# A change to a kernel

A Trainium2 kernel in raw Bass. Each change is traced through the code before it is run; then its result is given, and at the end why.

## The inputs

From the reference program:

~~~python
D_MODEL = 1024
BATCH = 1
SEQ = 256
DEPTH = 2
GRID_W = 64
CTX_LEN = 256
NORM_EPS = 1e-6
ROPE_THETA = 10000.0
Q_BLOCK = 128
GDN_HEADS = 8
GDN_DK = 64
GDN_DV = 64
GDN_CONV = 5
GDN_CHUNK = 64
GDN_QK_W = GDN_HEADS * GDN_DK
GDN_V_W = GDN_HEADS * GDN_DV
MLA_HEADS = 8
MLA_NOPE = 64
MLA_ROPE = 32
MLA_V = 64
MLA_Q_LORA = 256
MLA_KV_LORA = 128
NA_HEADS = 8
NA_DIM = 64
NA_WIN_H = 8
NA_WIN_W = 16
NA_W = NA_HEADS * NA_DIM
GQA_HEADS = 8
GQA_KV_HEADS = 2
GQA_DIM = 64
D_FF = -(-(8 * D_MODEL) // (3 * 256)) * 256
EVEN_SPLITS = (2 * GDN_QK_W + GDN_V_W, GDN_V_W, 2 * GDN_HEADS, 2 * GDN_HEADS, MLA_Q_LORA, MLA_KV_LORA, MLA_ROPE)
ODD_SPLITS = (NA_W, NA_W, NA_W, GQA_HEADS * GQA_DIM, GQA_KV_HEADS * GQA_DIM, GQA_KV_HEADS * GQA_DIM)
IN_EVEN = sum(EVEN_SPLITS)
IN_ODD = sum(ODD_SPLITS)
MIX_EVEN = GDN_V_W + MLA_HEADS * MLA_V
MIX_ODD = NA_W + GQA_HEADS * GQA_DIM
N_EVEN = (DEPTH + 1) // 2
N_ODD = DEPTH // 2
HEAD_DIM = 64
ATTN_WIDTH = D_MODEL // 2
KV_HEADS = 2
def setup_inputs(seed=0):
    out = dict(first_inputs(seed))
    for name, value in second_inputs(seed + 1).items():
        if name != "x":
            out[name + "_2"] = value
    return out
def setup_inputs(seed=0):
    import zlib
    import numpy as np
    out = dict(_drawn_inputs(seed))
    spreads = {}
    factors = {'mla_q_norm': 4.703,
     'mla_kv_norm': 2.98,
     'na_rpb': 12.351,
     'gqa_q_norm': 4.458,
     'gqa_k_norm': 4.477,
     'conv_ln_b_2': 4.665,
     'gdn_out_norm': 2.921}
    for name, (base, spread) in spreads.items():
        noise = np.random.default_rng([zlib.crc32(name.encode()), seed]).standard_normal(out[name].shape)
        drawn = base * np.exp(spread * noise) if base else spread * noise
        out[name] = jnp.asarray(drawn.astype(out[name].dtype))
    for name, factor in factors.items():
        out[name] = (out[name] * factor).astype(out[name].dtype)
    return out
~~~

## The kernel

This version passes the check below. Parts that the changes do not touch are left out, as marked.

~~~python
from contextlib import ExitStack
from dataclasses import dataclass
import concourse.bass as bass
from concourse import mybir
import numpy as np
F32 = mybir.dt.float32
I32 = mybir.dt.int32
ALU = mybir.AluOpType
ACT = mybir.ActivationFunctionType
AX = mybir.AxisListType.X
P = 128
D = 1024
KT = D // P
S = 256
T2 = 2 * S
GRID = 64
FF = 2816
# ... lines 18 to 38 left out
def pack_tiles(w, tiles, rows=None):
# ... lines 40 to 179 left out
    at, out = 0, {}
# ... lines 181 to 209 left out
    def __init__(self, sem):
        self.sem, self.n = sem, 0
    def reserve(self, k):
        b = self.n
        self.n += k
        return b
def need(eng, deps):
    for sig, count in deps:
        if count > 0:
            eng.wait_ge(sig.sem, count)
class Plan:
    ENGINES = ("sync", "gpsimd", "scalar", "vector", "tensor")
    def __init__(self, nc, ctx, const_at, vector_at, n_blocks):
        self.nc, self.ctx, self.const_at, self.vector_at = nc, ctx, const_at, vector_at
        self.n_chunks = -(-n_blocks // CB)
        self.programs = []
        self.counters = {}
        self.free = 0
        self.const = self.sbuf("constants", sum(n for _, n in const_at.values()))
        self.vec = self.sbuf("vector_params", sum(n for _, n in vector_at.values()))
        self.ring = self.sbuf("weight_ring", RING * CB * P).rearrange("p (r n) -> p r n", r=RING)
        self.psum = ctx.enter_context(nc.psum_tensor("banks", [P, 8, 512], F32))
        self.chunk_arrived = [self.counter(f"chunk_arrived_{i}") for i in range(RING)]
        self.taken = 0
        self.seen_chunk = -1
        self.last_use = {}
        self.steps = {"vector": self.counter("vector_order"), "scalar": self.counter("scalar_order"), "gpsimd": self.counter("gpsimd_order")}
    def sbuf(self, name, n, dt=F32):
        return self.ctx.enter_context(self.nc.sbuf_tensor(name, [P, n], dt))[:, :]
    def counter(self, name):
        if name not in self.counters:
            self.counters[name] = Counter(self.ctx.enter_context(self.nc.semaphore(name)))
        return self.counters[name]
    def c(self, name):
        at, n = self.const_at[name]
        return self.const[:, at:at + n]
    def v(self, name):
        at, n = self.vector_at[name]
        return self.vec[:, at:at + n]
    def bank(self, n, width=512):
        return self.psum[:, n, 0:width]
    def next_blocks(self, n, done):
        first = self.taken
# ... lines 253 to 266 left out
        for _ in range(n):
            pe.matmul(self.bank(bank, 2 * P), self.c("ident"), self.const[:, 0:2 * P], start=True, stop=True)
    def add(self, **programs):
        self.programs.append(programs)
# ... lines 271 to 278 left out
def matmul_stage(K, n_m, n_k, rhs, T, evac, deps, who=None, k_ready=None, rows=None, banks=(0, 1, 2, 3), squares=False):
    who = who or (lambda m: "scalar")
    made, out = K.counter("products"), {e: K.counter(f"taken_out_by_{e}") for e in ("scalar", "vector")}
    b = made.reserve(n_m)
    after = []
# ... lines 284 to 286 left out
    first = [K.next_blocks(n_k, (made, b + m + 1)) for m in range(n_m)]
# ... lines 288 to 326 left out
    K.add(tensor=tensor, scalar=taker("scalar"), vector=sum_squares if squares else taker("vector"))
# ... lines 328 to 333 left out
def token_stage(K, n_k, width, lhs, n_t, evac, deps, banks=(0, 1, 2, 3)):
    made, out = K.counter("products"), K.counter("taken_out_by_scalar")
    b, e = made.reserve(1), out.reserve(n_t)
    n = -(-width // P)
    first = K.next_blocks(n_k * n, (made, b + 1))
# ... lines 339 to 349 left out
    K.add(tensor=tensor, scalar=scalar)
# ... lines 351 to 353 left out
    counts = {"squared": n, "summed": n, "rooted": 1, "row_inverses": 1, "spread_inverses": 1, "applied": n_apply}
    sg = {c: K.counter(c) for c in counts}
    at = {c: sg[c].reserve(x) for c, x in counts.items()}
    square = K.square.rearrange("p i (j n) -> p (i j) n", n=S)
    n_square = square.shape[1]
    total, root, inverse = K.psum[:, 1:5:3, 0], K.token_root[:, 0:nt], K.token_inverse[:, 0:nt]
# ... lines 360 to 365 left out
                act.wait_ge(sg["summed"].sem, at["summed"] + i - n_square + 1)
            act.activation(square[:, i % n_square], src, ACT.Square).then_inc(sg["squared"].sem, 1)
        act.wait_ge(sg["summed"].sem, at["summed"] + n)
        act.activation(root, total, ACT.Sqrt, bias=K.c("eps"), scale=1.0 / D).then_inc(sg["rooted"].sem, 1)
    def tensor(pe):
        for i in range(n):
            pe.wait_ge(sg["squared"].sem, at["squared"] + i + 1)
            for t in range(nt):
                mm = pe.matmul(K.psum[:, 1 + 3 * t, 0:P], square[:, i % n_square, t * P:t * P + P], K.c("ones"), start=(i == 0), stop=(i == n - 1))
            mm.then_inc(sg["summed"].sem, 1)
        K.keep_busy(pe, 5, 1)
        pe.wait_ge(sg["row_inverses"].sem, at["row_inverses"] + 1)
        for t in range(nt):
            mm = pe.transpose(K.bank(spread_bank)[:, t * P:t * P + P], inverse[:, t:t + 1].to_broadcast([P, P]), K.c("ident"))
        mm.then_inc(sg["spread_inverses"].sem, 1)
    def vector(dve):
        dve.wait_ge(sg["rooted"].sem, at["rooted"] + 1)
        dve.reciprocal(inverse, root).then_inc(sg["row_inverses"].sem, 1)
        dve.wait_ge(sg["spread_inverses"].sem, at["spread_inverses"] + 1)
        apply(dve, K.bank(spread_bank, S), lambda ins: ins.then_inc(sg["applied"].sem, 1))
    K.add(scalar=scalar, tensor=tensor, vector=vector)
    return sg["applied"], at["applied"], [(sg["applied"], at["applied"] + n_apply)]
def token_norm(K, sums, T, apply, deps):
    summed, rooted, inverted, spread, applied = (K.counter(n) for n in ("summed", "rooted", "row_inverses", "spread_inverses", "applied"))
    su, ro, iv, sp, ap = summed.reserve(1), rooted.reserve(1), inverted.reserve(1), spread.reserve(1), applied.reserve(KT)
    nt = T // P
    total, root, inverse = K.psum[:, 4, 0:nt], K.token_root[:, 0:nt], K.token_inverse[:, 0:nt]
    def scalar(act):
        act.wait_ge(summed.sem, su + 1)
        act.activation(root, total, ACT.Sqrt, bias=K.c("eps"), scale=1.0 / D).then_inc(rooted.sem, 1)
# ... lines 396 to 409 left out
    K.add(scalar=scalar, tensor=tensor, vector=vector)
    return applied, ap, [(applied, ap + KT)]
def root_table(K):
    K.add(scalar=lambda act: act.activation(K.spare, K.c("eps"), ACT.Sqrt))
def modulated_norm(K, h, T, lo, gain, shift, out, deps, src_ready=None, beside=None, spread_bank=4):
# ... lines 415 to 423 left out
    applied, ap, ready = row_norm(K, [h[:, k, lo:lo + T] for k in range(KT)], apply, deps, KT, src_ready, spread_bank)
# ... lines 425 to 435 left out
    K.add(scalar=scalar)
# ... lines 437 to 451 left out
    applied, ap, ready = token_norm(K, K.sums[:, 0:T], T, apply, deps)
    return ready, lambda k: [(applied, ap + k + 1)]
class Modulation:
    def __init__(self, K, layer, n, silu, mod, product_bank, turned_bank, row=None, split=None, first_bank=None):
        self.K, self.layer, self.n, self.silu, self.mod = K, layer, n, silu, mod
        self.banks, self.split, self.first_bank = (product_bank, turned_bank), split or KT, first_bank
        self.sig = [K.counter(x) for x in ("mod_product", "mod_kept", "mod_turned", "mod_added")]
        self.at = [x.reserve(m) for x, m in zip(self.sig, (KT, 2 if split else 1, 1, 1))]
        self.first = []
        if not split:
            self.reserve(0, KT)
        self.row = K.root[:, self.at[1] % 2, :] if row is None else row
    def reserve(self, lo, hi):
        for k in range(lo, hi):
            self.first.append(self.K.next_blocks(16, (self.sig[0], self.at[0] + k + 1)))
# ... lines 467 to 477 left out
    def product(self, pe, lo=0, hi=KT):
        if lo == 0:
            need(pe, self.K.silu_ready)
        for k in range(lo, hi):
            for j in range(4):
                self.K.arrived(pe, self.first[k] + 4 * j)
                o = self.K.psum[32 * j:32 * j + 32, self.first_bank if k < self.split < KT else self.banks[0], :]
                mm = pe.matmul(o, self.silu[:, k, :], self.K.block(self.first[k] + 4 * j, 4), start=(k in (0, self.split)), stop=(k in (self.split - 1, KT - 1)))
            mm.then_inc(self.sig[0].sem, 1)
    def keep(self, act):
        if self.at[2] >= 2:
            act.wait_ge(self.sig[2].sem, self.at[2] - 1)
        need(act, self.after(0))
        act.activation(self.row, self.K.bank(self.banks[0]), ACT.Copy).then_inc(self.sig[1].sem, 1)
# ... lines 492 to 501 left out
    def add(self, dve):
        need(dve, self.after(2))
        bias = self.K.v("b_mod").rearrange("p (l n j m) -> p l n j m", l=2, n=3, j=4)[:, self.layer, self.n]
        two = self.K.bank(self.banks[1]).rearrange("p (m j c x) -> p j m c x", m=4, j=4, c=2)[:, :, :, :, 0]
        out = self.mod[:, self.layer, 16 * self.n:16 * self.n + 16, :].rearrange("p (j m) c -> p j m c", j=4)
        dve.tensor_tensor(out=out, in0=two, in1=bc(bias, 3, 2), op=ALU.add).then_inc(self.sig[3].sem, 1)
def first_norm(K, h, piece, gains, gain, shift, out, tokens_ready, constants_ready, rest_of_constants):
    by_scalar, by_vector = (1, 3, 5), (0, 2, 4, 6, 7)
    counts = {"squared": KT, "n_paired": KT // 2, "summed": 1, "rooted": 1, "row_inverses": 1, "spread_inverses": 1, "n_unit": KT, "n_gains": 1,
              "n_by_scalar": len(by_scalar), "n_by_vector": len(by_vector)}
    sg = {n: K.counter(n) for n in counts}
    at = {n: sg[n].reserve(c) for n, c in counts.items()}
    nt = T2 // P
    total, root, inverse = K.psum[:, 0:nt, 0], K.token_root[:, 0:nt], K.token_inverse[:, 0:nt]
# ... lines 516 to 528 left out
        mm.then_inc(sg["summed"].sem, 1)
        piece.product(pe, 3, 5)
        pe.wait_ge(sg["row_inverses"].sem, at["row_inverses"] + 1)
        for t in range(nt):
            mm = pe.transpose(K.bank(5)[:, t * P:t * P + P], inverse[:, t:t + 1].to_broadcast([P, P]), K.c("ident"))
        mm.then_inc(sg["spread_inverses"].sem, 1)
# ... lines 535 to 543 left out
            act.activation(out[:, k, :], h[:, k, :], ACT.Square).then_inc(sg["squared"].sem, 1)
        act.wait_ge(sg["summed"].sem, at["summed"] + 1)
        act.activation(root, total, ACT.Sqrt, bias=K.c("eps"), scale=1.0 / D).then_inc(sg["rooted"].sem, 1)
# ... lines 547 to 556 left out
            dve.wait_ge(sg["squared"].sem, at["squared"] + 2 * m + 2)
            dve.tensor_tensor(out=out[:, 2 * m, :], in0=out[:, 2 * m, :], in1=out[:, 2 * m + 1, :], op=ALU.add).then_inc(sg["n_paired"].sem, 1)
        dve.wait_ge(sg["rooted"].sem, at["rooted"] + 1)
        dve.reciprocal(inverse, root).then_inc(sg["row_inverses"].sem, 1)
        dve.wait_ge(sg["spread_inverses"].sem, at["spread_inverses"] + 1)
# ... lines 562 to 572 left out
    K.add(tensor=tensor, scalar=scalar, vector=vector)
# ... lines 574 to 583 left out
    K.add(vector=vector)
# ... lines 585 to 593 left out
def attention_stage(K, rounds, outs, deps, buf, beside=None):
# ... lines 595 to 597 left out
    sg = {x: K.counter(x) for x in names}
    at = {x: sg[x].reserve(c) for x, c in names.items()}
    by = [i % 4 == 3 for i in range(n)]
    kept = [K.counter("turned_out_by_scalar"), K.counter("turned_out_by_vector")]
    kept_at = [kept[v].reserve(1) + 1 for v in by]
    prob, probT, small, spread = buf
    maximum, total, inverse = small[:, 0:4], small[:, 4:8], small[:, 8:12]
# ... lines 605 to 735 left out
class TokenProjection:
# ... lines 737 to 760 left out
    def hit(self, name, i):
        return (self.sg[name], self.at[name] + i)
# ... lines 763 to 793 left out
    def product(self, pe, p, i):
        K, n = self.K, self.n
        if i in (1, 2, 4):
            need(pe, self.k_ready(2 * p + (i != 1)))
            left = {1: self.a11, 2: self.a12, 4: self.a22}[i][:, p]
        else:
            g = [lo <= p < hi for lo, hi in self.groups].index(True)
            need(pe, [self.hit("f_tokens", g + 1)])
            left = self.a21[:, p] if i == 7 else self.s[g][{5: 0, 6: 1, 3: 2}[i]][:, p - self.groups[g][0]]
        right = {1: (0, 0), 2: (1, 0), 3: (1, 1)}.get(i)
        if right:
            K.arrived(pe, self.begin[p])
            b = self.weights(p, *right)
        else:
            need(pe, [self.hit("f_weights", p + 1)])
            b = self.t[p % 2][{5: 0, 6: 1, 7: 2, 4: 3}[i]]
        return pe.matmul(self.bank[i], left, b, start=(p == 0), stop=(p == n - 1))
# ... lines 811 to 863 left out
    def combine(self, dve):
# ... lines 865 to 880 left out
        dve.tensor_scalar(partial, sums[:, 0:4:3], 1.0 / D, EPS, ALU.mult, ALU.add).then_inc(sg["summed"].sem, 1)
        need(dve, [self.final(3)])
        add(1, 1, 3).then_inc(sg["f_quarters"].sem, 1)
    def scale(self, dve):
        sg, y = self.sg, self.y
        root, inverse = self.K.token_root[:, 0:2], self.K.token_inverse[:, 0:2]
        for half in (1, 0):
            iv = inverse[:, half:half + 1]
            need(dve, [self.hit("rooted", 2 - half)])
            dve.reciprocal(iv, root[:, half:half + 1]).then_inc(sg["row_inverses"].sem, 1)
            need(dve, [self.hit("row_inverses", 2 - half)])
            for q in (2, 3) if half else (0,):
                dve.tensor_scalar(y[:, q], y[:, q], iv, None, ALU.mult).then_inc(sg["taken_out_by_vector"].sem, 1)
    def residual(self, dve, h, gain, tiles):
        lo = self.half * S
        for k in tiles:
            need(dve, [self.hit("turned", k // 2 * 2 + 2)])
            x = h[:, k, lo:lo + S]
            dve.scalar_tensor_tensor(out=x, in0=self.tile(k), scalar=gain(k, self.half), in1=x, op0=ALU.mult, op1=ALU.add).then_inc(self.sg["applied"].sem, 1)
# ... lines 900 to 919 left out
class ContextKeys:
    def __init__(self, K, u, gk, gv):
        self.K, self.u, self.gk, self.gv = K, u, gk, gv
        self.made = K.counter("products")
        self.at = self.made.reserve(2)
        self.first = K.next_blocks(2 * KT, (self.made, self.at + 2))
# ... lines 926 to 979 left out
class WideOut:
    def __init__(self, K, R, mix, piece):
        self.K, self.piece, self.u = K, piece, R.u.rearrange("p (k n) -> p k n", k=KT)
        area = Area(R.arena[:, 0:14848])
        weight_sums = [[area.get(512) for _ in range(4)] for _ in range(2)]
        groups = [(0, 2), (2, 4)]
        first, second = (by_group([area.get(4, P) for _ in range(3)], groups) for _ in range(2))
        banks = {1: 0, 2: 1, 3: 2, 4: 4, 5: 5, 6: 6, 7: 7}
        common = dict(banks=banks, weight_sums=weight_sums, k_ready=lambda k: [], groups=groups)
        ys = [R.y[:, 2048 * i:2048 * i + 2048].rearrange("p (q n) -> p q n", q=4) for i in range(2)]
        steps = {0: (0, 2), 3: (2, 4)}
        self.a = TokenProjection(K, mix[:, :, 0:S], KT, first, y=ys[0], half=0, turned=(3, 3, 3, 3), behind=lambda p: piece.reserve(*steps.get(p, (0, 0))), **common)
        free = self.a.final(4)
        self.b = TokenProjection(K, mix[:, :, S:], KT, second, y=ys[1], half=1, ahead=2, turned=(5, 7, 3, 2), sets_free=[free, free], **common)
        piece.reserve(4, KT)
        self.squares = R.y[:, 0:2048].rearrange("p (k n) -> p k n", k=KT)
    def shift(self, act, tiles):
        for k in tiles:
            need(act, [(self.unit, self.unit_at + k + 1)])
            act.activation(self.u[:, k, 0:S], self.u[:, k, 0:S], ACT.Identity, bias=self.next_shift(k, 0)).then_inc(self.shifted.sem, 1)
    def run(self, h, gain, next_gain, next_shift, attention_done):
        K, a, b, u, piece = self.K, self.a, self.b, self.u, self.piece
        a.reserve_tail()
        counts = {"squared": KT, "summed": 1, "rooted": 1, "n_unit": KT, "shifted": KT}
# ... lines 1004 to 1008 left out
        root, inverse = K.root[:, 0, 0:S], K.inverse[:, 0, 0:S]
        def tensor(pe):
# ... lines 1011 to 1045 left out
            def sums(pe):
                for k in range(KT):
                    need(pe, [hit("squared", k + 1)])
                    mm = pe.matmul(K.bank(3, S), K.c("ones"), self.squares[:, k], start=(k == 0), stop=(k == KT - 1))
                mm.then_inc(sg["summed"].sem, 1)
# ... lines 1051 to 1055 left out
        def scalar(act):
# ... lines 1057 to 1061 left out
            for k in range(KT):
                act.activation(self.squares[:, k], h[:, k, 0:S], ACT.Square).then_inc(sg["squared"].sem, 1)
            b.take_first(act)
            need(act, [hit("summed", 1)])
            act.activation(root, K.bank(3, S), ACT.Sqrt, bias=K.c("eps"), scale=1.0 / D).then_inc(sg["rooted"].sem, 1)
# ... lines 1067 to 1104 left out
class WideDown:
    GROUPS = [(0, 4), (4, 8), (8, 11)]
    def __init__(self, K, R, wide, hidden, n_k, weight_sums, quarters):
# ... lines 1108 to 1110 left out
        first, second = ([m.get(4, P) for _ in range(3)] for _ in range(2))
# ... lines 1112 to 1124 left out
    def run(self, h, gain, next_gain, next_shift, banks_free, keys):
        K, a, b, u, n = self.K, self.a, self.b, self.u, self.a.n
        a.reserve_tail()
        counts = {"squared": KT, "summed": 1, "rooted": 1, "applied": KT, "shifted": KT}
# ... lines 1129 to 1132 left out
        root, inverse = K.root[:, 0, 0:S], K.inverse[:, 0, 0:S]
        banks = {1: [a.hit("f_first", 1)], 2: [a.hit("f_quarters", 1)], 3: [a.hit("f_quarters", 4)]}
        def tensor(pe):
# ... lines 1136 to 1146 left out
            mm.then_inc(sg["summed"].sem, 1)
# ... lines 1148 to 1152 left out
        def scalar(act):
            a.norm(act)
            need(act, [a.hit("applied", KT)])
            for k in range(KT):
                act.activation(self.squares[:, k], h[:, k, 0:S], ACT.Square).then_inc(sg["squared"].sem, 1)
            need(act, [hit("summed", 1)])
            act.activation(root, K.bank(3, S), ACT.Sqrt, bias=K.c("eps"), scale=1.0 / D).then_inc(sg["rooted"].sem, 1)
            for k in range(KT):
                need(act, [hit("applied", k + 1)])
                act.activation(u[:, k, 0:S], u[:, k, 0:S], ACT.Identity, bias=next_shift(k, 0)).then_inc(sg["shifted"].sem, 1)
            b.norm(act)
        def vector(dve):
# ... lines 1165 to 1182 left out
            for k in range(KT):
                dve.scalar_tensor_tensor(out=u[:, k, 0:S], in0=h[:, k, 0:S], scalar=next_gain(k, 0), in1=inverse, op0=ALU.mult, op1=ALU.mult).then_inc(sg["applied"].sem, 1)
# ... lines 1185 to 1191 left out
class QuarterPairs:
    H = KT // 2
    def __init__(self, K, u, n_pairs, token_sums, sums, quarters, first_out):
        self.K, self.u, self.n, self.n_groups = K, u, n_pairs, n_pairs // 2
        self.t, self.s, self.z, self.p1 = token_sums, sums, quarters, first_out
        counts = {"f_weights": n_pairs, "f_tokens": 4, "f_products": n_pairs, "f_first": self.n_groups, "f_quarters": self.n_groups, "f_gate": self.n_groups, "f_hidden": self.n_groups}
        self.sg = {c: K.counter(c) for c in counts}
        self.at = {c: self.sg[c].reserve(x) for c, x in counts.items()}
        self.begin = K.taken
        assert self.begin % CB == 0
        for p in range(n_pairs):
            K.next_blocks(CB, (self.sg["f_products"], self.at["f_products"] + p + 1))
    def hit(self, name, i):
        return (self.sg[name], self.at[name] + i)
    def quarter(self, p, i):
        return self.K.block(self.begin + CB * p + self.H * i, self.H)
    def outs(self, g):
        first = 4 * ((self.n_groups - 1 - g) % 2)
        b = [self.K.bank(first + i).rearrange("p (i n) -> p i n", i=2) for i in range(4)]
        return {1: b[0][:, 0], 2: b[1][:, 0], 6: b[1][:, 1], 7: b[2][:, 0], 5: b[2][:, 1], 3: b[3][:, 0], 4: b[3][:, 1], "2,6": b[1], "3,4": b[3]}
    def banks_free(self):
        before, last = self.hit("f_quarters", self.n_groups - 1), self.hit("f_quarters", self.n_groups)
# ... lines 1214 to 1233 left out
    def add_tokens(self, dve, k_ready):
        H, u, added = self.H, self.u, self.sg["f_tokens"]
        t1, t2, t3, t4 = self.t
        need(dve, k_ready(KT - 1))
# ... lines 1238 to 1243 left out
    def product(self, pe, p, i, k_ready=None):
# ... lines 1245 to 1251 left out
            a = self.s[p % 2][{5: 0, 6: 1, 7: 2, 3: 3}[i]]
        else:
            K.arrived(pe, self.begin + CB * p)
            a = self.quarter(p, left)
        right, o = self.right(i), self.outs(g)[i][:, x * P:x * P + P]
        for k in range(H):
            if k_ready:
# ... lines 1259 to 1265 stand in the diff
        self.product(pe, 1, 2)
        self.product(pe, 0, 3)
        for i in (7, 5, 6):
            self.product(pe, 0, i)
        self.product(pe, 0, 4).then_inc(self.sg["f_products"].sem, 1)
# ... lines 1271 to 1281 stand in the diff
        need(act, [self.hit("f_products", 2 * g + 2)])
        if g:
            need(act, [self.hit("f_quarters", g)])
        act.activation(self.p1, self.outs(g)[1], ACT.Copy).then_inc(self.sg["f_first"].sem, 1)
    def combine(self, dve, g):
        step, o, z = self.K.in_turn(dve, "vector"), self.outs(g), self.z
        need(dve, [self.hit("f_first", g + 1)])
        if g:
            need(dve, [self.hit("f_gate", g)])
            need(dve, [self.hit("f_hidden", g)])
        step(dve.tensor_tensor(out=z[:, 0:5:4], in0=bc(self.p1, 1, 2), in1=o["2,6"], op=ALU.add))
        step(dve.tensor_tensor(out=z[:, 5], in0=z[:, 4], in1=o[7], op=ALU.add))
        step(dve.tensor_tensor(out=z[:, 1:4:2], in0=z[:, 4:6], in1=bc(o[5], 1, 2), op=ALU.add))
        dve.tensor_tensor(out=z[:, 1:3], in0=z[:, 1:6:4], in1=o["3,4"], op=ALU.add).then_inc(self.sg["f_quarters"].sem, 1)
def gated_pairs(K, made, hidden, token_sums, y, k_ready, meanwhile):
    n = FF // P // 2
    groups = [(lo, min(lo + 4, n)) for lo in range(0, n, 4)]
    down = TokenProjection(K, hidden, FF // P, by_group(token_sums, groups), made.s, y, lambda k: [made.hit("f_hidden", k // 2 + 1)], groups, ahead=2, sets_free=made.sets_free())
    tiles = lambda g: hidden[:, 2 * g:2 * g + 2, :].rearrange("p f n -> p (f n)").rearrange("p (q n) -> p q n", q=4)
    part = lambda x: made.z[:, 0:4, x * P:x * P + P]
    def scalar(act):
        for g in range(n):
            made.take_first(act, g)
            need(act, [made.hit("f_quarters", g + 1)])
# ... lines 1306 to 1308 left out
    def vector(dve):
        made.add_tokens(dve, k_ready)
        made.add_weights(dve, 1)
        for g in range(n):
# ... lines 1313 to 1317 left out
            dve.tensor_tensor(out=tiles(g), in0=tiles(g), in1=part(1), op=ALU.mult).then_inc(made.sg["f_hidden"].sem, 1)
            if g == 2:
                meanwhile["vector"](dve)
            if g in (4, 8):
                down.add_tokens(dve, g // 4 - 1)
            if g == n - 2:
                down.add_weights(dve, 0)
        down.add_weights(dve, 1)
# ... lines 1326 to 1351 stand in the diff
            if g == n - 2:
# ... lines 1353 to 1359 stand in the diff
    def __init__(self, K, u, n_f, hidden, token_sums, sums, quarters, first_out):
        self.K, self.u, self.n = K, u, n_f
        self.hidden, self.t, self.s, self.z, self.p1 = hidden, token_sums, sums, quarters, first_out
        counts = {"f_weights": n_f, "f_tokens": 4, "f_products": n_f, "f_first": n_f, "f_quarters": n_f, "f_gate": n_f // 2, "f_hidden": n_f // 2}
        self.sg = {c: K.counter(c) for c in counts}
        self.at = {c: self.sg[c].reserve(x) for c, x in counts.items()}
        self.begin = K.taken
        assert self.begin % CB == 0
        for p in range(n_f):
            K.next_blocks(CB, (self.sg["f_products"], self.at["f_products"] + p + 1))
# ... lines 1370 to 1387 left out
    def hit(self, name, i):
        return (self.sg[name], self.at[name] + i)
    def ready(self, k):
        return [self.hit("f_hidden", k // 2 + 1)]
    def run(self, k_ready, others_ready, second_half, meanwhile, down):
# ... lines 1393 to 1396 left out
        def tensor(pe):
            def product(p, i):
# ... lines 1399 to 1406 left out
                if p >= 2 and i == 1:
                    pe.wait_ge(sg["f_quarters"].sem, at["f_quarters"] + p - 1)
                a = self.quarter(p, left) if left is not None else self.s[p % 2][{5: 0, 6: 1, 7: 2, 3: 3}[i]]
                for k in range(H):
                    if p == 0 and i in (1, 2):
                        need(pe, k_ready(k if i == 1 else H + k))
# ... lines 1413 to 1435 left out
        def scalar(act):
            for p in range(n):
                act.wait_ge(sg["f_products"].sem, at["f_products"] + p + 1)
                if p:
                    act.wait_ge(sg["f_quarters"].sem, at["f_quarters"] + p)
                act.activation(self.p1, self.outs(p)[1], ACT.Copy).then_inc(sg["f_first"].sem, 1)
                if p % 2 == 0:
                    act.wait_ge(sg["f_quarters"].sem, at["f_quarters"] + p + 1)
                    act.activation(self.hidden[:, p:p + 2, :].rearrange("p f n -> p (f n)"), z[:, 0:4].rearrange("p i n -> p (i n)"), ACT.Silu).then_inc(sg["f_gate"].sem, 1)
        def vector(dve):
# ... lines 1446 to 1457 left out
            for p in range(n):
# ... lines 1459 to 1467 left out
                dve.tensor_tensor(out=z[:, 1:3], in0=z[:, 1:6:4], in1=o["3,4"], op=ALU.add).then_inc(sg["f_quarters"].sem, 1)
                if p % 2:
                    dve.wait_ge(sg["f_quarters"].sem, at["f_quarters"] + p + 1)
# ... lines 1471 to 1480 left out
class Area:
    def __init__(self, *regions):
        self.regions = [[r, 0] for r in regions]
# ... lines 1484 to 1494 left out
def bc(ap, axis, n):
    ap = ap.unsqueeze(axis)
    return ap.to_broadcast([n if i == axis else s for i, s in enumerate(ap.shape)])
def delta_stage(K, B, G, pairs, fills, last_gate, deps):
# ... lines 1499 to 1523 left out
    def tensor(pe):
# ... lines 1525 to 1560 left out
        def spread(j):
            if j:
                pe.wait_ge(sg["g_o_out"].sem, at["g_o_out"] + per["g_o_out"] * (j - 1) + 2)
            for u, (d, t) in enumerate(pairs[j]):
                for h in range(HEADS):
                    p, i = h % 2, h // 2
                    s = 4 * p + i
                    mm = pe.matmul(K.bank(4 + u)[halves[p], i * P:i * P + P], G["egc"][:, d, t, s:s + 1].to_broadcast([P, 64]), K.c("ident"), start=True, stop=True)
                mm.then_inc(sg["g_spread"].sem, 1)
# ... lines 1570 to 1682 left out
    def scalar(act):
# ... lines 1684 to 1712 left out
        for j in range(NP):
            for lv in range(1, 6):
                for u in range(2):
                    act.wait_ge(sg["g_prod"].sem,
                                at["g_prod"] + per["g_prod"] * j + 2 * (lv - 1) + u + 1)
                    act.activation(PR[u].rearrange("p (q i) n -> p q (i n)", q=2), K.psum[:, 2 * u:2 * u + 2, 0:256], ACT.Copy).then_inc(sg["g_prod_out"].sem, 1)
# ... lines 1719 to 1723 left out
            for u in range(2):
                act.wait_ge(sg["g_uw"].sem, at["g_uw"] + per["g_uw"] * j + u + 1)
                act.activation(U[u], K.bank(3 * u), ACT.Copy)
                act.activation(W[u].rearrange("p i (n c) -> p n i c", n=2), K.psum[:, (1, 4)[u]:(3, 6)[u], 0:256].rearrange("p n (i c) -> p n i c", i=4), ACT.Copy).then_inc(sg["g_uw_out"].sem, 1)
# ... lines 1728 to 1731 left out
    def gpsimd(pool):
        need(pool, deps)
        def sources(j):
            for u, (d, t) in enumerate(pairs[j]):
                if j:
                    pool.wait_ge(sg["g_qk"].sem, at["g_qk"] + per["g_qk"] * (j - 1) + u + 1)
                pool.tensor_tensor(out=E[u], in0=bc(within[:, d], 1, 8), in1=bc(G["g"][:, t, 8 * d:8 * d + 8], 2, 64), op=ALU.mult).then_inc(sg["g_a"].sem, 1)
# ... lines 1739 to 1853 left out
def even_projections(K, R, u, k_ready, qkvT, gate, qd, kvd, kpe, ktok, vtok, pads, conv, narrow, low_squares):
# ... lines 1855 to 1858 left out
    NF = 19
# ... lines 1860 to 1963 left out
        def root(i):
            act.wait_ge(sg["e_sum"].sem, at["e_sum"] + i + 1)
            if i >= 4:
                act.wait_ge(sg["e_unit"].sem, at["e_unit"] + i - 3)
            act.activation(roots[i % 4], sum_bank(i), ACT.Sqrt, bias=K.c("eps")).then_inc(sg["e_root"].sem, 1)
# ... lines 1969 to 2081 left out
    def gpsimd(pool):
        for a in pads:
            ins = pool.memset(a, 0.0)
        ins.then_inc(sg["e_cleared"].sem, 1)
# ... lines 2086 to 2126 left out
def even_mixer(K, R, u, k_ready, mod_pieces):
    T = T2
# ... lines 2129 to 2167 left out
    O = B["O"]
# ... lines 2169 to 2258 left out
    def gpsimd(pool):
        pool.wait_ge(sg["l_key"].sem, at["l_key"] + 1)
        pool.dma_start(k[64:96], bc(kpe[64:96, :], 1, HEADS)).then_inc(spread.sem, 16)
# ... lines 2262 to 2281 left out
    def sums(pe):
        need(pe, squares_made)
        for i in range(2):
            pe.matmul(K.bank(4 + i), K.c("halves"), K.square[:, i], start=True, stop=True)
        pe.matmul(K.bank(6), K.c("halves"), K.inverse[:, 1], start=True, stop=True).then_inc(sg["h_sums"].sem, 1)
# ... lines 2287 to 2351 left out
    def gpsimd(pool):
        need(pool, deps)
        for r in range(4):
            for h in range(HEADS):
                src = bass.AP(rpb.tensor, rpb.offset + (h * 15 + 7 - r) * 31 + 15 - 63, [[1, 64], [31, 4], [1, 64]])
                pool.dma_start(R.table[64 * (r % 2):64 * (r % 2) + 64, h, r // 2, :].rearrange("p (a b) -> p a b", a=4), src).then_inc(loaded.sem, 16)
# ... lines 2358 to 2394 left out
def sparse_mixer(K, R, layer, u, deps, k_ready, ahead):
# ... lines 2396 to 2537 left out
    def scalar(act):
# ... lines 2539 to 2563 left out
        for m in range(len(tiles)):
            take(m)
            if m == 12:
                act.wait_ge(sg["in_centred"].sem, at["in_centred"] + 1)
                act.activation(K.square[:, 0:2, 0:S], xc, ACT.Square).then_inc(sg["in_squared"].sem, 1)
# ... lines 2569 to 2573 left out
            elif m == 14:
                act.wait_ge(sg["in_variance"].sem, at["in_variance"] + 1)
                act.activation(K.root[:, 0, 0:S], K.bank(7, S), ACT.Sqrt, bias=K.c("ln_eps"), scale=1.0 / 256).then_inc(sg["in_root"].sem, 1)
# ... lines 2577 to 2595 left out
    def vector(dve):
# ... lines 2597 to 2619 left out
        def add(i):
            dve.wait_ge(sg["in_relu"].sem, at["in_relu"] + i + 1)
            for j in range(2):
                for t in range(2):
                    base = work[t] if i or j else causal[:, t, 0:P * (t + 1)]
                    ins = dve.scalar_tensor_tensor(out=work[t], in0=relu[:, i % 2, j, t * P:t * P + P * (t + 1)], scalar=wi[:, t, 2 * i + j:2 * i + j + 1],
                                                   in1=base, op0=ALU.mult, op1=ALU.add)
                if j == 0:
                    step(ins)
            ins.then_inc(sg["in_added"].sem, 1)
            dve.wait_ge(sg["in_added"].sem, at["in_added"] + i + 1)
# ... lines 2631 to 2635 left out
        def normalise():
            dve.wait_ge(sg["in_root"].sem, at["in_root"] + 1)
            step(dve.reciprocal(K.inverse[:, 0, 0:S], K.root[:, 0, 0:S]))
            dve.tensor_tensor(out=xc, in0=xc, in1=bc(K.inverse[:, 0, 0:S], 1, 2), op=ALU.mult).then_inc(sg["in_normed"].sem, 1)
# ... lines 2640 to 2673 left out
    rounds = [Round(q=lambda j, i=i, t=t: q[part(j), i, t * P:t * P + P], k=lambda j, t=t: kk[part(j), 0, 0:P * (t + 1)],
                    v=lambda j, kt: values[:, kt, 64 * j:64 * j + 64], n=P * (t + 1),
                    bias=lambda j, t=t: mask[:, t, 0:P * (t + 1)]) for t in range(2) for i in range(4)]
# ... lines 2677 to 2680 left out
def program(nc, weights, const, vectors, x, p_in, rows, rpb, positions, out, const_at, vector_at, n_blocks):
    with ExitStack() as ctx:
# ... lines 2683 to 2746 left out
        def gain(layer, s):
            return lambda k, hf: gains[:, layer, s, k, hf:hf + 1]
        def shift(layer, part):
            return lambda k, hf: mod[:, layer, 8 * part + k, hf:hf + 1]
        kr = first_norm(K, h, Modulation(K, 0, 0, silu, mod, 4, 6), gain_products(0, (0,)), gain(0, 0), shift(0, 0), u, have, have_first, rest_of_constants)
# ... lines 2752 to 2761 left out
        token_sums = [y[:, 2 * i:2 * i + 2, :].rearrange("p k n -> p (k n)").rearrange("p (k n) -> p k n", k=4) for i in range(4)]
# ... lines 2763 to 2765 left out
        class OutProjection:
            def __init__(self, mix, groups, n_early, regions):
                fa = Area(*regions)
                self.weight_sums, self.token_sums = [[fa.get(512) for _ in range(4)] for _ in range(2)], [fa.get(4, P) for _ in range(3)]
                self.token_sums = by_group(self.token_sums, groups)
                self.mix, self.groups, self.n_early, self.last = mix, groups, n_early, []
            def ahead(self, ready):
# ... lines 2773 to 2776 left out
                def sums(pool):
                    need(pool, ready)
                    to.add_weights(pool, 0, "gpsimd")
                    if n == 2:
                        to.add_tokens(pool, 0, "gpsimd")
                    to.add_weights(pool, 1, "gpsimd")
                K.add(gpsimd=sums)
            def run(self, gain, r):
                self.last += r
                to = self.to
                def sums(dve):
                    need(dve, r)
                    dve.wait_ge(to.sg["f_weights"].sem, to.at["f_weights"] + 2)
                    if self.n_early == 2:
                        dve.wait_ge(to.sg["f_tokens"].sem, to.at["f_tokens"] + 1)
                    for g in range(1 if self.n_early == 2 else 0, 2):
                        to.add_tokens(dve, g)
# ... lines 2794 to 2796 left out
        token_y = R.y[:, 0:4 * 512].rearrange("p (q n) -> p q n", q=4)
        pair_quarters = R.extra.rearrange("p (i n) -> p i n", i=6)
        for layer in range(2):
            T, lo = (T2, 0) if layer == 0 else (S, S)
            if layer == 1:
                early = keys.reserve_taken()
                kr, _ = modulated_norm(K, h, S, S, gain(1, 0), shift(1, 0), u[:, :, S:], [], tiles, beside={"tensor": keys.early_values, "scalar": keys.take_early})
                R.mixed = R.arena[:, 10820:10820 + KT * S].rearrange("p (k n) -> p k n", k=KT)
                wo = OutProjection(R.mixed, [(0, 3), (3, 4)], 3, (R.u, R.y[:, 2048:]))
                r = odd_mixer(K, R, odd, keys, u, r + early, kr, table_loaded, wo.ahead)
                r, tiles = wo.run(gain(1, 1), r)
            if layer == 1:
                fa = Area(R.arena)
                hidden, down_sums = fa.get(22, T), [fa.get(11, P) for _ in range(3)]
                pair_sums = [[fa.get(512) for _ in range(4)] for _ in range(2)]
                token_sums = [u[:, 4 * (i // 2):4 * (i // 2) + 4, S + P * (i % 2):S + P * (i % 2) + P] for i in range(4)]
                pairs = QuarterPairs(K, u, FF // P, token_sums, pair_sums, pair_quarters, K.inverse[:, 1, 0:S])
                K.add(vector=lambda dve, pairs=pairs: pairs.add_weights(dve, 0))
            beside = {"tensor": lambda pe: last_piece.product(pe, 7, 8), "scalar": lambda act: out_even.shift(act, range(4, 8))}
            kr, _ = modulated_norm(K, h, S, S, gain(layer, 2), shift(layer, 3), u if layer else u[:, :, S:], [], tiles, beside=None if layer else beside)
# ... lines 2817 to 2822 left out
            if layer == 0:
                down = WideDown(K, R, wide, wide_hidden, FF // P, (s0, s1), quarters)
                r = wide.run(context_ready, kr, last_piece.after(1), {"tensor": last_piece.turn, "vector": last_piece.add, "done": last_piece.after(3)}, down)
# ... lines 2826 to 2829 left out
                _, r, tiles = down.run(h, gain(0, 3), gain(1, 0), shift(1, 0), r, keys)
                table_loaded = bias_load(K, R, rpb, r)
            else:
                down, r = gated_pairs(K, pairs, hidden, down_sums, token_y, kr, tables)
                root_table(K)
                r, tiles = down.run(h, gain(layer, 3), r)
        token_sums = [R.y[:, 512 * i:512 * i + 512].rearrange("p (k n) -> p k n", k=4) for i in range(4)]
        lat = h[:, :, S:T2]
# ... lines 2838 to 2845 left out
        u2 = R.u[:, 0:KT * S].rearrange("p (k n) -> p k n", k=KT)
        y2 = R.y[:, 0:KT * S].rearrange("p (k n) -> p k n", k=KT)
        R.mix2 = R.m[:, 0:KT * S].rearrange("p (k n) -> p k n", k=KT)
        for layer in range(2):
            def plain(name, layer=layer):
                return lambda k, hf: K.v(name)[:, 8 * layer + k:8 * layer + k + 1]
            kr, _ = modulated_norm(K, h, S, S, plain("norm_mix_pre"), None, u2, [], tiles)
            wo = OutProjection(R.mix2, [(0, 2), (2, 4)], 2, (R.arena[:, SPARSE_ATTENTION:],))
            r = sparse_mixer(K, R, layer, u2, r, kr, wo.ahead)
            r, tiles = wo.run(plain("norm_mix_post"), r)
            fa = Area(R.arena)
            hidden, pair_sums = fa.get(FF2 // P, S), [[fa.get(512) for _ in range(4)] for _ in range(2)]
# ... lines 2858 to 2865 stand in the diff
            root_table(K)
            def embed(dve, m, ps):
                K.in_turn(dve, "vector")(dve.tensor_tensor(out=y2[:, m, :], in0=y2[:, m, :], in1=ps, op=ALU.mult))
                return dve.tensor_tensor(out=lat[:, m, :], in0=lat[:, m, :], in1=y2[:, m, :], op=ALU.add)
            embedded = K.counter("taken_out_by_vector")
            tiles = lambda k, base=embedded.n: [(embedded, base + k + 1)]
            r = matmul_stage(K, KT, 2, lambda k, layer=layer: pT[:, layer, k, :], S, embed, r + [(p_ready, pb + 16)], who=lambda m: "vector", banks=(0, 2, 3, 5))
        stored = K.counter("stored")
        final = r
        def store(sp):
            need(sp, final)
            sp.dma_start(out, lat).then_inc(stored.sem, 16)
# ... lines 2878 to 2881 left out
        def _(sp):
# ... lines 2883 to 2888 left out
        def _(pool):
# ... lines 2890 to 2893 left out
        def _(act):
# ... lines 2895 to 2898 left out
        def _(dve):
# ... lines 2900 to 2903 left out
        def _(pe):
# ... lines 2905 to 2907 left out
def kernel(**inputs):
    import concourse.bacc as bacc
    from concourse.bass_utils import run_bass_kernel_spmd
    x = {k: np.asarray(v) for k, v in inputs.items()}
# ... lines 2912 to 2917 left out
    const_at, n_const = layout({k: v.shape[1] for k, v in parts.items()})
# ... lines 2919 to 2935 left out
~~~

## The check

Each version is built for the chip and then run in the instruction-level simulator with its race detector on. The run must end, and the outputs must be finite and agree with the reference within bounds. A version can fail by a data race, a semaphore race, a deadlock, NaN or inf, wrong values, a read of memory that it has not written, or a refusal by the build. The simulator fills memory that was never written with NaN and refuses most reads of bytes that still belong to an earlier tile.

## Change 1, to the kernel above

~~~diff
--- before.py
+++ after.py
@@ -1259,7 +1259,7 @@
                 need(pe, k_ready(k if i == 1 else H + k))
             mm = pe.matmul(o, a[:, k * P:k * P + P], right[:, k], start=(k == 0), stop=(k == H - 1))
         return mm
-    def products(self, pe, k_ready):
+    def products(self, pe, k_ready, sums=None, spread=None, kept=()):
         self.product(pe, 0, 1, k_ready)
         self.product(pe, 1, 1)
         self.product(pe, 0, 2, k_ready)
@@ -1271,11 +1271,19 @@
         self.product(pe, 1, 3)
         for i in (7, 5, 6):
             self.product(pe, 1, i)
+        if sums:
+            sums(pe)
         self.product(pe, 1, 4).then_inc(self.sg["f_products"].sem, 1)
         for p in range(2, self.n):
             if p % 2 == 0 and p >= 4:
                 need(pe, [self.hit("f_quarters", p // 2 - 1)])
-            for i in (1, 2, 4, 7, 5, 6):
+            self.product(pe, p, 1)
+            if p == 2 and spread:
+                spread(pe)
+            self.product(pe, p, 4)
+            if p == 2:
+                need(pe, kept)
+            for i in (2, 7, 5, 6):
                 self.product(pe, p, i)
             self.product(pe, p, 3).then_inc(self.sg["f_products"].sem, 1)
     def take_first(self, act, g):
@@ -1326,26 +1334,93 @@
         down.add_tokens(dve, 2)
     K.add(tensor=lambda pe: made.products(pe, k_ready), scalar=scalar, vector=vector)
     return down, made.banks_free()
-def squared_pairs(K, made, hidden, token_sums, y, k_ready):
+class LateFactor:
+    def __init__(self, K, h, gain, out, src_ready):
+        self.K, self.h, self.gain, self.out, self.src_ready = K, h, gain, out, src_ready
+        counts = {"applied": KT, "squared": KT, "n_presummed": KT - 1, "summed": 1, "rooted": 1, "row_inverses": 1, "spread_inverses": 1, "n_factor": 1}
+        self.sg = {c: K.counter(c) for c in counts}
+        self.at = {c: self.sg[c].reserve(x) for c, x in counts.items()}
+        self.square = K.square.rearrange("p i (j n) -> p (i j) n", n=S)
+        self.total, self.factor = K.root[:, 0, 0:S], K.root[:, 0, S:2 * S]
+    def hit(self, name, i):
+        return (self.sg[name], self.at[name] + i)
+    def gained(self, k):
+        return [self.hit("applied", k + 1)]
+    def scale(self, act):
+        lat = slice(S, T2)
+        for k in range(KT):
+            need(act, self.src_ready(k))
+            act.activation(self.out[:, k], self.h[:, k, lat], ACT.Copy, scale=self.gain(k, 1)).then_inc(self.sg["applied"].sem, 1)
+        for k in range(KT):
+            if k >= 4:
+                need(act, [self.hit("n_presummed", max(1, k - 4))])
+            act.activation(self.square[:, k % 4], self.h[:, k, lat], ACT.Square).then_inc(self.sg["squared"].sem, 1)
+    def presum(self, dve):
+        for k in range(1, KT):
+            need(dve, [self.hit("squared", k + 1)])
+            if k > 1:
+                need(dve, [self.hit("n_presummed", k - 1)])
+            first = self.square[:, 0] if k == 1 else self.total
+            dve.tensor_tensor(out=self.total, in0=first, in1=self.square[:, k % 4], op=ALU.add).then_inc(self.sg["n_presummed"].sem, 1)
+    def sums(self, pe):
+        need(pe, [self.hit("n_presummed", KT - 1)])
+        for t in range(S // P):
+            mm = pe.matmul(self.K.psum[:, 1, t:t + 1], self.total[:, t * P:t * P + P], self.K.c("ones")[:, 0:1], start=True, stop=True)
+        mm.then_inc(self.sg["summed"].sem, 1)
+    def root(self, act):
+        need(act, [self.hit("summed", 1)])
+        act.activation(self.K.token_root[:, 0:2], self.K.psum[:, 1, 0:2], ACT.Sqrt, bias=self.K.c("eps"), scale=1.0 / D).then_inc(self.sg["rooted"].sem, 1)
+    def invert(self, dve):
+        need(dve, [self.hit("rooted", 1)])
+        dve.reciprocal(self.K.token_inverse[:, 0:2], self.K.token_root[:, 0:2]).then_inc(self.sg["row_inverses"].sem, 1)
+    def spread(self, pe):
+        need(pe, [self.hit("row_inverses", 1)])
+        for t in range(S // P):
+            mm = pe.transpose(self.K.bank(1)[:, t * P:t * P + P], self.K.token_inverse[:, t:t + 1].to_broadcast([P, P]), self.K.c("ident"))
+        mm.then_inc(self.sg["spread_inverses"].sem, 1)
+    def keep(self, act):
+        need(act, [self.hit("spread_inverses", 1)])
+        act.activation(self.factor, self.K.bank(1, S), ACT.Copy).then_inc(self.sg["n_factor"].sem, 1)
+    def kept(self):
+        return [self.hit("n_factor", 1)]
+def squared_pairs(K, made, hidden, token_sums, y, late):
     n = FF2 // P // 4
     groups = [(4 * g, 4 * g + 4) for g in range(4)]
     down = TokenProjection(K, hidden, FF2 // P, by_group(token_sums, groups), made.s, y, lambda k: [made.hit("f_hidden", k // 4 + 1)], groups, ahead=2, sets_free=made.sets_free())
     tiles = lambda g: hidden[:, 4 * g:4 * g + 4, :].rearrange("p f n -> p (f n)")
     by_quarter = lambda g: tiles(g).rearrange("p (x q n) -> p q x n", x=2, q=4)
+    scaled = K.counter("f_scaled")
+    sc = scaled.reserve(n)
+    k_ready = late.gained
+    def gpsimd(pool):
+        need(pool, late.kept())
+        factor = bc(late.factor.rearrange("p (t n) -> p t n", t=2), 1, 2)
+        for g in range(n):
+            need(pool, [made.hit("f_quarters", g + 1)])
+            for x in range(2):
+                z = made.z[:, 0:4, x * P:x * P + P].rearrange("p (f t) n -> p f t n", t=2)
+                ins = pool.tensor_tensor(out=z, in0=z, in1=factor, op=ALU.mult)
+            ins.then_inc(scaled.sem, 1)
     def scalar(act):
+        late.scale(act)
+        late.root(act)
+        late.keep(act)
         for g in range(n):
             made.take_first(act, g)
-            need(act, [made.hit("f_quarters", g + 1)])
+            act.wait_ge(scaled.sem, sc + g + 1)
             act.activation(by_quarter(g), made.z[:, 0:4].rearrange("p q (x n) -> p q x n", x=2), ACT.Relu).then_inc(made.sg["f_gate"].sem, 1)
             need(act, [made.hit("f_gate", g + 1)])
             act.activation(tiles(g), tiles(g), ACT.Square).then_inc(made.sg["f_hidden"].sem, 1)
     def vector(dve):
         made.add_tokens(dve, k_ready)
         made.add_weights(dve, 1)
+        late.presum(dve)
         for g in range(n):
             for p in (2 * g + 2, 2 * g + 3):
                 if p < made.n:
                     made.add_weights(dve, p)
+                if p == 2:
+                    late.invert(dve)
             made.combine(dve, g)
             if g in (2, 4, 6):
                 down.add_tokens(dve, g // 2 - 1)
@@ -1353,7 +1428,7 @@
                 down.add_weights(dve, 0)
         down.add_weights(dve, 1)
         down.add_tokens(dve, 3)
-    K.add(tensor=lambda pe: made.products(pe, k_ready), scalar=scalar, vector=vector)
+    K.add(tensor=lambda pe: made.products(pe, k_ready, late.sums, late.spread, late.kept()), scalar=scalar, vector=vector, gpsimd=gpsimd)
     return down, made.banks_free()
 class WideFeedForward:
     H = KT // 2
@@ -2858,8 +2933,7 @@
             down_sums = [fa.get(16, P)] + [a.rearrange("p (i n) -> p i n", i=16) for a in (R.y[:, KT * S:2 * KT * S], R.m[:, 0:KT * S])]
             pairs = QuarterPairs(K, u2, FF2 // P // 2, token_sums, pair_sums, pair_quarters, K.inverse[:, 1, 0:S])
             K.add(vector=lambda dve, pairs=pairs: pairs.add_weights(dve, 0))
-            kr, _ = modulated_norm(K, h, S, S, plain("norm_mlp_pre"), None, u2, [], tiles, spread_bank=1)
-            down, r = squared_pairs(K, pairs, hidden, down_sums, token_y, kr)
+            down, r = squared_pairs(K, pairs, hidden, down_sums, token_y, LateFactor(K, h, plain("norm_mlp_pre"), u2, tiles))
             root_table(K)
             r, tiles = down.run(h, plain("norm_mlp_post"), r)
             r = matmul_stage(K, KT, KT, lambda k: lat[:, k, :], S, lambda e, m, ps: e.activation(y2[:, m, :], ps, ACT.Sigmoid), [], k_ready=tiles)
~~~

### Trace

1. The diff, hunk by hunk.
- `products` takes `sums`, `spread`, `kept`. `sums(pe)` goes before `product(1, 4)`. For p >= 2 the order becomes 1, 4, 2, 7, 5, 6, 3, with `spread` after `product(2, 1)` and `need(pe, kept)` after `product(2, 4)`.
- `LateFactor` is new. It touches u2, `K.square`, `K.root[:, 0, :]`, `token_root`, `token_inverse` and PSUM bank 1, with counters `applied`, `squared`, `n_presummed`, `summed`, `rooted`, `row_inverses`, `spread_inverses`, `n_factor`.
- `squared_pairs` gains a gpsimd program on `made.z`, a counter `f_scaled`, the late calls on scalar and vector, and `k_ready = late.gained`.
- The caller drops `modulated_norm(... spread_bank=1)` and passes `LateFactor(..., u2, tiles)`.

2. Algebra and shapes. u2 becomes h * gain, and the quarters are linear in u2, so a per-token factor may be applied to z before Relu. `down_sums` has 16 tiles for four groups of four, so FF2 // P = 32, there are 16 pairs and 8 groups. `by_quarter` splits each pair's two feature tiles by 256 tokens into q = (f, t). The gpsimd view `"p (f t) n -> p f t n"` is [P, 2, 2, 128], and `bc(late.factor..., 1, 2)` repeats over f. The shapes and the token axis agree. `act.activation(self.factor, self.K.bank(1, S), ACT.Copy)` puts the factor in `K.root`, and z is also written as a DVE-combined buffer outside the banks, so gpsimd gets no PSUM operand.

3. z hand-over. Group 0: the last `tensor_tensor` of `combine` raises `f_quarters` to 1, gpsimd waits for 1, scales x = 0 and 1, and raises `f_scaled` to sc + 1; scalar waits for that and reads. Combine of group 1 waits `f_gate` 1 before rewriting z. Group 7 goes the same way with 8. The increment sits only on the second gpsimd instruction. The Trainium skill says the Q7 cores can drift apart, but an instruction completes only when all eight cores finish, and each core takes its instructions in FIFO order, so the second completion covers the first. Closed.

4. Square slots. `self.square[:, k % 4]` is reused from k = 4. Trip 4 overwrites slot 0 after `n_presummed` 1, and trip 5 overwrites slot 1 after the same count, since presum k = 1 reads both. Trip 6 waits for 2 and trip 7 for 3, which are the reads of slots 2 and 3. Presum k = 7 waits `squared` 8 and `n_presummed` 6. Closed.

5. Can the engines deadlock? PE stops in `sums` for `n_presummed` 7. DVE reaches presum after `add_tokens` (needs `applied`, raised by scalar) and `add_weights(dve, 1)`. Scalar raises all 8 `applied`, then squares with waits that presum meets. Then `summed` frees `root`, DVE calls `invert` after `add_weights(2)`, PE passes product (1, 4) and (2, 1), then `spread`, scalar `keep`, and `need(pe, kept)`. Scalar reaches `take_first(0)` after `keep`, and PE does not need it before then. No cycle shows in the printed lines; the waits inside `add_weights` are left out.

6. Bank 1. Group 0 has `first = 4 * ((8 - 1 - 0) % 2)` = 4, so banks 4 to 7; group 1 uses banks 0 to 3. `sums` writes bank 1 during group 0. `root` reads it, `row_inverses` follows `rooted`, and only then does `spread` write it. Pair 2 uses banks 0 and 3 for products 1 and 4, and writes bank 1 with product 2 after `kept`. Products 4 and 3 share bank 3, but each is a finished accumulation before the other starts, so clearing bits loses no data. Closed.

7. The start of group 0. Earlier, products followed a norm that had consumed every tile. Now `product(0, 1, k_ready)` may start when tile 0 is scaled, and product (0, 2) on bank 5 at tile 4. Does the residual still read those banks? The default `turned` banks of the OutProjection are left out, so no finding rests on them.

8. The `applied` counter. `LateFactor` makes `self.sg = {c: K.counter(c) for c in counts}`, and `counter(name)` returns one semaphore per name. The residual that makes h, in `TokenProjection.residual`, ends with `.then_inc(self.sg["applied"].sem, 1)` on DVE, once for each tile. The table building that `sg` is left out, but every printed one maps a name to `K.counter(name)`, and `WideDown` waits on this very count: `need(act, [a.hit("applied", KT)])`. So `tiles(k)` waits on `applied` at R + k + 1, with R the residual's base, and `LateFactor` reserves R + 8 to R + 16 of the same semaphore.

9. Does anything hold the scalar increments back until all 8 residual increments are in? Run `scale`. Trip 0: `need(act, self.src_ready(0))` waits for R + 1, met by DVE tile 0. The activation then raises `applied`, perhaps to R + 2. Trip 1: `src_ready(1)` waits for R + 2. That value can be reached by DVE's tile 1, or by scalar's own trip 0 while DVE is still at tile 1. In the latter case scalar reads h tile 1 before or during its update. By trip 7 the wait for R + 8 can be met by, for example, four DVE and four scalar increments. No wait in the loop separates the two series.

10. The readers downstream have the same fault. PE waits `gained(0)` = R + 9, which needs nine increments out of two unordered series: one scalar increment and eight DVE ones, or five of one and four of the other. The count no longer says which tile is made.

11. Was this harmless before? The removed norm also counted under `applied`, as `row_norm` lists it, but its increments came on DVE, behind `spread_inverses`, which needs the sums of all the squares and so all eight tiles. The residual's increments come on DVE too, and one engine's increments stay in order, so the two series could not mix; with that block gone, scalar joins the semaphore after tile 0. `WideOut.run` counts its unit tiles under `n_unit`, apart from `applied`. The other reused names do not mix this way: `squared`, `summed`, `rooted` and `row_inverses` of the out projection belong to steps before its residual.

12. Weighing. The hand-over of z, the square slots and bank 1 close. The bank overlap of step 7 is undecided. The fault of steps 8 to 10 lies on the first new wait, `need(act, self.src_ready(k))` at k = 1: its threshold can be met by DVE's increment or by scalar's own. The race on h follows from that wait and comes after it. The one assumption is that the left-out table uses the shared name, as every printed table does. The forecast is a semaphore race on `applied`.

Verdict before the run: it fails with a semaphore race (chance of passing: 9 in 100).

### Result

The version failed with a semaphore race.

~~~text
SemaphoreRace: Activation (I-2442) waits for semaphore $215 applied >= 90, which can be met by DVE (I-5848) (incremented it to 90) and also by DVE (I-5848) (incremented it to 90), DVE (I-5850) (incremented it to 91), DVE (I-5852) (incremented it to 92), DVE (I-5854) (incremented it to 93), DVE (I-5856) (incremented it to 94), DVE (I-5858) (incremented it to 96), DVE (I-5860) (incremented it to 97): on hardware the wait may pass after either.
~~~

## Trying a fix

Steps 8 and 9 found this. Activation's wait for `applied` >= 90 fits trip 1's `R + 2` with R = 88. The message credits DVE with 90 to 94, 96 and 97; the missing 95 fits scalar's own increment. The gained tiles need a count apart from the residual's.

~~~diff
--- before.py
+++ after.py
@@ -1338,5 +1338,5 @@
     def __init__(self, K, h, gain, out, src_ready):
         self.K, self.h, self.gain, self.out, self.src_ready = K, h, gain, out, src_ready
-        counts = {"applied": KT, "squared": KT, "n_presummed": KT - 1, "summed": 1, "rooted": 1, "row_inverses": 1, "spread_inverses": 1, "n_factor": 1}
+        counts = {"shifted": KT, "squared": KT, "n_presummed": KT - 1, "summed": 1, "rooted": 1, "row_inverses": 1, "spread_inverses": 1, "n_factor": 1}
         self.sg = {c: K.counter(c) for c in counts}
         self.at = {c: self.sg[c].reserve(x) for c, x in counts.items()}
@@ -1346,10 +1346,10 @@
         return (self.sg[name], self.at[name] + i)
     def gained(self, k):
-        return [self.hit("applied", k + 1)]
+        return [self.hit("shifted", k + 1)]
     def scale(self, act):
         lat = slice(S, T2)
         for k in range(KT):
             need(act, self.src_ready(k))
-            act.activation(self.out[:, k], self.h[:, k, lat], ACT.Copy, scale=self.gain(k, 1)).then_inc(self.sg["applied"].sem, 1)
+            act.activation(self.out[:, k], self.h[:, k, lat], ACT.Copy, scale=self.gain(k, 1)).then_inc(self.sg["shifted"].sem, 1)
         for k in range(KT):
             if k >= 4:
~~~

The residual keeps `applied` with DVE alone, while the gained tiles count under `shifted`, whose printed increments all come from scalar, so each threshold names one tile. No semaphore is added. The remaining risk is the early start: product (0, 2) writes bank 5 once tile 4 is gained, while the residual may still read turned tiles from left-out banks. The old norm already wrote bank 4 that early. Passing is more likely than not. Chance of passing: 71 in 100.

The patched version deadlocked.

~~~text
DeadlockException: Deadlock detected!
simulate(): machine quiescent with 58 timeline(s) still parked — deadlock:
  core 0 I-15023: parked on DeviceAcquire { device: Engine { engine: PE, component: WAIT_STAGE }, role: OTHER, parts: DeviceParts { mask: 65535, mode: 0 } }
  core 0 I-15023: parked on SemWait { wait: SyncWait { sync_type: semaphore, id: 216, ant_name: Some("shifted"), wait_mode: sem_ge_imm, wait_value: Some(49), wait_reg: None }, receive_overhead_ns: 29 }
  core 0 I-15025: parked on DeviceAcquire { device: Engine { engine: PE, component: WAIT_STAGE }, role: OTHER, parts: DeviceParts { mask: 65535, mode: 0 } }
  core 0 I-15027: parked on DeviceAcquire { device: Engine { engine: PE, component: WAIT_STAGE }, role: OTHER, parts: DeviceParts { mask: 65535, mode: 0 } }
[cut]
~~~

### A second try, on top of the first

The run shows that the first fault is gone, but that patch brought a new one: its borrowed name `shifted` carries an unsound base. PE is parked at `shifted` >= 49, base 48 plus one, which no increment supplies; the rest of the message is cut. The first run saw all eight residual increments, up to 97, so the waits in `scale` can be met. Six reservations of KT make 48: `WideOut`, `WideDown`, three modulated norms of the first network, and the `norm_mix_pre` norm, whose shift is None. Likely that last one reserves eight in left-out lines and raises none, which leaves the count eight short. The repair needs a scalar-only count whose reservations all match increments. `n_factor` can hold nine: eight gained tiles, then the kept factor, without another semaphore.

~~~diff
--- before.py
+++ after.py
@@ -1338,5 +1338,5 @@
     def __init__(self, K, h, gain, out, src_ready):
         self.K, self.h, self.gain, self.out, self.src_ready = K, h, gain, out, src_ready
-        counts = {"shifted": KT, "squared": KT, "n_presummed": KT - 1, "summed": 1, "rooted": 1, "row_inverses": 1, "spread_inverses": 1, "n_factor": 1}
+        counts = {"squared": KT, "n_presummed": KT - 1, "summed": 1, "rooted": 1, "row_inverses": 1, "spread_inverses": 1, "n_factor": KT + 1}
         self.sg = {c: K.counter(c) for c in counts}
         self.at = {c: self.sg[c].reserve(x) for c, x in counts.items()}
@@ -1346,10 +1346,10 @@
         return (self.sg[name], self.at[name] + i)
     def gained(self, k):
-        return [self.hit("shifted", k + 1)]
+        return [self.hit("n_factor", k + 1)]
     def scale(self, act):
         lat = slice(S, T2)
         for k in range(KT):
             need(act, self.src_ready(k))
-            act.activation(self.out[:, k], self.h[:, k, lat], ACT.Copy, scale=self.gain(k, 1)).then_inc(self.sg["shifted"].sem, 1)
+            act.activation(self.out[:, k], self.h[:, k, lat], ACT.Copy, scale=self.gain(k, 1)).then_inc(self.sg["n_factor"].sem, 1)
         for k in range(KT):
             if k >= 4:
@@ -1383,5 +1383,5 @@
         act.activation(self.factor, self.K.bank(1, S), ACT.Copy).then_inc(self.sg["n_factor"].sem, 1)
     def kept(self):
-        return [self.hit("n_factor", 1)]
+        return [self.hit("n_factor", KT + 1)]
 def squared_pairs(K, made, hidden, token_sums, y, late):
     n = FF2 // P // 4
~~~

Each layer now reserves nine of `n_factor` and scalar raises nine: eight in `scale`, one in `keep`. PE and DVE wait for the tile counts, and PE and gpsimd wait for the ninth before touching bank 1 or z. Scalar's increments stay in order, so no later one can stand in for an earlier. What remains is the early start of product (0, 2) beside residual reads from left-out turned banks, which the deadlock may have hidden. Chance of passing: 77 in 100.

The patched version passed the check.

In the printed code only scalar raises `n_factor`, and the run found no race or deadlock with it; the patch cures the fault (the patched version was not run on a chip) and keeps all of the change's overlap. Try 2's unmatched reservation is a guess at left-out lines; if right, it is still there, and the starting kernel passed the check with it. "saw all eight residual increments" is inferred: the message lists seven. "before touching bank 1" is false: `sums` and `spread` write it before the ninth increment; only the products after `need(pe, kept)`, from product (2, 2) on, wait for it.

## Why change 1 failed

The rule comes from the code: a count that two unordered engines can reach in more than one way does not say whose increments it holds. The removed norm's increments had come on DVE, in order behind the residual's.

The deadlock adds a second rule: a base taken by `reserve` holds only if every earlier reservation on that name is matched by increments.

A chip would be harmed by the first fault: scalar may read a tile of h before its residual has landed. The Trainium skill calls the engines independent processors, synchronized only through semaphores.

The trace in hindsight. Steps 8 and 9 decided it: one name, two engines, and no wait between the series. Step 8 inferred the shared semaphore across a left-out table, and the first message confirms it, though it names no scalar increment. Step 9's "four DVE and four scalar increments" is possible: trip 7 comes after seven scalar increments, so four of them can have counted. Step 7 rested on left-out bank defaults and step 5 on the waits inside `add_weights`; the patched version keeps those lines, so the simulator found no fault there in that run, which settles nothing for a chip.

To carry over. When a change moves increments to another engine and no wait holds them back, look up each reused counter name and check, for each wait on that semaphore, that every increment it does not count is ordered after the wait or after the increments it counts, and that each earlier reservation on it is matched by increments.
